# A change to a kernel

A Trainium2 kernel in raw Bass. Each change is traced through the code before it is run; then its result is given, and at the end why.

## The inputs

From the reference program:

~~~python
D_MODEL = 1024
BATCH = 1
SEQ = 1024
DEPTH = 2
DEC_BATCH = 8
DEC_SEQ = 4
PAST_LEN = 1024
PAGE_SIZE = 128
N_MIXERS = 2
N_META = 16
EPS = 1e-6
NEG_INF = -1e30
N_HEADS = 16
HEAD_DIM = D_MODEL // N_HEADS
N_KV_HEADS = 4
GROUP = N_HEADS // N_KV_HEADS
ATT_WIDTH = N_HEADS * HEAD_DIM
KV_WIDTH = N_KV_HEADS * HEAD_DIM
WINDOW = 128
ATT_BLOCK = 128
N_BUCKETS = 32
MAX_DISTANCE = 128
M_PROJ_FACTOR = 2
M_INNER = M_PROJ_FACTOR * D_MODEL
M_HEADS = 4
M_HEAD_DIM = M_INNER // M_HEADS
CONV_WIDTH = 4
MLSTM_CHUNK = 64
kernel_name = 'hybrid_swa_mlstm_meta_decode_step'
~~~

The reference program's inputs, by name, type and shape:

~~~text
x_prompt: float32 [1, 1024, 1024]
x_sample: float32 [8, 4, 1024]
cache_swa_k: float32 [1, 8, 128, 4, 64]
cache_swa_v: float32 [1, 8, 128, 4, 64]
cache_swa_meta_k: float32 [1, 8, 16, 4, 64]
cache_swa_meta_v: float32 [1, 8, 16, 4, 64]
state_mlstm_c: float32 [1, 8, 4, 512, 512]
state_mlstm_n: float32 [1, 8, 4, 512]
state_mlstm_m: float32 [1, 8, 4]
state_mlstm_conv: float32 [1, 8, 3, 2048]
meta_tokens: float32 [16, 1024]
rel_bias: float32 [32, 16]
norm_w: float32 [2, 1024]
swa_w_in: float32 [1, 1024, 2560]
swa_q_norm: float32 [1, 64]
swa_k_norm: float32 [1, 64]
swa_sinks: float32 [1, 16]
swa_w_out: float32 [1, 1024, 1024]
mlstm_w_in: float32 [1, 1024, 6144]
mlstm_conv_w: float32 [1, 4, 2048]
mlstm_conv_b: float32 [1, 2048]
mlstm_wq: float32 [1, 4, 512, 512]
mlstm_wk: float32 [1, 4, 512, 512]
mlstm_wv: float32 [1, 4, 512, 512]
mlstm_w_gates: float32 [1, 6144, 8]
mlstm_b_gates: float32 [1, 8]
mlstm_head_norm: float32 [1, 2048]
mlstm_skip: float32 [1, 2048]
mlstm_w_out: float32 [1, 2048, 1024]
~~~

## The kernel

This version passes the check below. Parts that the changes do not touch are left out, as marked.

~~~python
import numpy as np
import concourse.bass as bass
from concourse import mybir
F32 = mybir.dt.float32
F32R = mybir.dt.float32r
ALU = mybir.AluOpType
ACT = mybir.ActivationFunctionType
AX = mybir.AxisListType
D = 1024
SEQ = 1024
DECB = 8
DECT = 4
META = 16
NH = 16
HD = 64
KVH = 4
WIN = 128
NBK = 32
INNER = 2048
MH = 4
MD = 512
CW = 4
EPS = 1e-6
NEG = -1e30
P = 128
NPR = META + SEQ
NSM = DECB * DECT
T = NPR + NSM
GRP = 360
TP = 3 * GRP
KT = D // P
NBLK = SEQ // WIN
RBAND = 384
RMETA = 144
RROW = RBAND + RMETA + META
KEYS = META + 2 * WIN
# ... lines 37 to 39 left out
class Idx:
    def __init__(self, a, g=0, U=0):
        self.a, self.g, self.U = a, g, U
    @property
    def v(self):
        return self.a + self.g * self.U if self.U else self.a
    def __add__(self, k):
        return Idx(self.a + k, self.g, self.U)
    def div(self, k):
        assert self.U % k == 0
        return self.a // k + self.g * (self.U // k) if self.U else self.a // k
    def mod(self, k):
        assert self.U % k == 0
        return self.a % k
# ... lines 54 to 66 left out
def due(n):
    n = n.v if isinstance(n, Idx) else n
    return max(n, 0) if isinstance(n, int) else n
# ... lines 70 to 75 left out
def diagonal_onehot():
# ... lines 77 to 81 left out
    oh = np.zeros((NBK + 1, RROW), np.float32)
# ... lines 83 to 85 left out
    oh[bucket(dist)[seen], u[seen]] = 1.0
# ... lines 87 to 91 left out
def build(nc, a, o):
    sems = {}
    sem_suffix = ['']
    def sem(name):
        if name not in sems:
            sems[name] = nc.alloc_semaphore(name + sem_suffix[0])
        return sems[name]
    BASE = 1152
    def sb(name, shape, off, dt=F32):
        assert BASE + off + 4 * int(np.prod(shape[1:])) <= 229368, name
        return nc.alloc_sbuf_tensor_at("sb_" + name, shape, dt, offset=BASE + off)
# ... lines 103 to 105 left out
        return bass.AP(tensor=ap.tensor, offset=offset, ap=pattern)
    cur = [0]
    def const(name, shape):
        n = 4 * int(np.prod(shape[1:]))
        t = sb(name, shape, cur[0])
        cur[0] += -(-n // 32) * 32
        return t
    ident = const("ident", [P, P])
    ones = const("ones", [P, P])
    headsum = const("headsum", [P, P])
    epsc = const("epsc", [P, 1])
# ... lines 117 to 120 left out
    normw = vcol[:, 0:16].rearrange("p (l k) -> p l k", l=2)
    hvec = const("hvec", [P, 7, 4])
    convw_h = hvec[:, 0:4, :]
    convb_h, hnorm_h, skip_h = hvec[:, 4, :], hvec[:, 5, :], hvec[:, 6, :]
    relb = const("relb", [NBK + 1, NH])
    onehot_at = cur[0]
    onehot = const("onehot", [NBK + 1, RROW])
    rtab = const("rtab", [NH, RROW])
# ... lines 129 to 136 stand in the diff
    whi = [sb(f"whi{i}", [P, KT * P], WB + (NSLOT + i) * SLOT, F32R) for i in range(NSLOT)]
    wlo = [sb(f"wlo{i}", [P, KT * P], WB + (2 * NSLOT + i) * SLOT, F32R) for i in range(NSLOT)]
    BIG = WB + 3 * NSLOT * SLOT
    TB = -(-4 * TP // 32) * 32
    def tiles(name, n, first, dt=F32):
        return sb(name, [P, n, TP], BIG + first * TB, dt)
    hh, hl = tiles("hh", KT, 0, F32R), tiles("hl", KT, KT, F32R)
    kqv = tiles("kqv", 12, 16)
    gate = tiles("gate", KT, 28)
    xT = tiles("xT", KT, 16)
    M0 = BIG + 28 * TB
# ... lines 148 to 154 stand in the diff
        at[0] += -(-4 * int(np.prod(shape[1:])) // 32) * 32
        assert at[0] <= BIG + 16 * TB
        return t
    bias = abuf("bias", [P, NH, KEYS])
# ... lines 159 to 167 left out
    S0 = [BIG + 36 * TB]
# ... lines 169 to 185 left out
    probS = [sb(f"probS{i}", [P, SKEYS], BIG + 26624 + 640 * i) for i in range(2)]
    pts = [sb(f"pts{i}", [P, 3, P], BIG + 26624 + 1280 + 1536 * i) for i in range(2)]
    sstat = sbuf2("sstat", [P, 2, 6])
# ... lines 189 to 214 stand in the diff
        t = sb(name, shape, R0[0], dt)
        R0[0] += -(-4 * int(np.prod(shape[1:])) // 32) * 32
# ... lines 217 to 274 left out
    ps = [nc.alloc_psum_tensor(f"ps{i}", [P, 3, 512], F32) for i in range(2)]
    pm = [nc.alloc_psum_tensor(f"pm{i}", [P, 512], F32) for i in range(2)]
    xT_d = scratch("xT", [KT, P, TP])
    x1T_d = scratch("x1T", [KT, P, TP])
# ... lines 279 to 290 left out
    def split_hi(act, n, used):
        q = n.mod(NSLOT)
        act.wait_ge(sem(f"w_loaded{q}"), due(16 * n.div(NSLOT) + 16))
        act.wait_ge(sem("ps_full"), due(used))
        act.activation(whi[q][:, :], wraw[q][:, :], ACT.Copy).then_inc(sem("w_hi"), 1)
    def split_lo(dve, n):
        q = n.mod(NSLOT)
        dve.wait_ge(sem("w_hi"), due(n + 1))
        dve.tensor_tensor(wlo[q][:, :], wraw[q][:, :], whi[q][:, :].bitcast(F32), ALU.subtract)\
            .then_inc(sem("w_lo"), 1)
    def product(pe, n, mt, k, c, ah, al, mid=None, made=None):
        q, s = n.mod(NSLOT), mt.mod(2)
        pe.wait_ge(sem("w_lo"), due(n + 1))
        pe.wait_ge(sem(f"ps_free{s}"), due(mt.div(2)))
        H = whi[q][:, :].rearrange("p (k m) -> p k m", k=k)
        L = wlo[q][:, :].rearrange("p (k m) -> p k m", k=k)
        for kk in range(k):
            if made is not None:
                pe.wait_ge(sem("rms_lo"), made + kk + 1)
            for i, (w, x) in enumerate(((H, ah), (H, al), (L, ah))):
                for g in range(3):
                    last = pe.matmul(ps[s][:, g, 0:GRP], w[:, kk, c * P:(c + 1) * P],
                                     x[:, kk, g * GRP:(g + 1) * GRP],
                                     start=(kk == 0 and i == 0), stop=(kk == k - 1 and i == 2))
            if mid is not None:
                mid(kk)
        last.then_inc(sem("ps_full"), 1)
# ... lines 318 to 355 stand in the diff
        act.wait_ge(sem("hn_grp"), due(n))
        act.activation(sq[m.mod(2)][:, 0, :], kqv[:, bass.ds(m.v, 1), :].rearrange("p a c -> p (a c)"), ACT.Square)\
# ... lines 358 to 366 left out
    def hn_act(act, m):
# ... lines 368 to 370 left out
        for g in range(3):
            act.wait_ge(sem("hn_grp"), due(3 * m.v + g + 1))
            act.activation(r[:, 0, g * GRP:(g + 1) * GRP], pm[(3 * m.mod(2) + g) % 2][:, 0:GRP], ACT.Ln,
                           bias=epsc[:, 0:1], scale=1.0 / HD).then_inc(sem("hn_ln"), 1)
# ... lines 375 to 439 left out
        gp.tensor_tensor(x, x, r.to_broadcast([P, 4, 2 * P]), ALU.mult).then_inc(sem("scaled"), 1)
# ... lines 441 to 444 left out
        pe.wait_ge(sem("scaled"), due(s + 1))
# ... lines 446 to 503 left out
    NTT = 9
# ... lines 505 to 579 left out
        for dst, src in ((kc[q], a["cache_swa_k"][0, one]), (vc[q], a["cache_swa_v"][0, one]),
                         (kmt[q], a["cache_swa_meta_k"][0, one]), (vmt[q], a["cache_swa_meta_v"][0, one])):
# ... lines 582 to 621 left out
    def samp_softmax_dve(dve, b):
        q = b.mod(2)
        st = sstat[:, q, :]
# ... lines 625 to 632 left out
    def samp_exp(act, b):
        q = b.mod(2)
        st = sstat[:, q, :]
# ... lines 636 to 663 left out
    def samp_out_dve(dve, b):
        q = b.mod(2)
        st = sstat[:, q, :]
# ... lines 667 to 678 left out
    def samp_gate(dve, b):
        q = b.mod(2)
        dve.wait_ge(sem("sa_ot"), due(b + 1))
        for f in range(2):
            r = slice(64 * f, 64 * f + 64)
            for kv in range(KVH):
                src = pm[q][0:HD, P + 32 * kv:P + 32 * kv + 16].rearrange("d (a f t) -> d a f t", f=2, t=DECT)[:, :, f, :]
# ... lines 686 to 688 left out
    NS0, NS1 = 20, 8
# ... lines 690 to 704 left out
    def turn_dve(dve):
        for n in range(0, len(TURNS), 2):
            dve.wait_ge(sem("tk_turned"), n + 1)
            dst, at_ = turned_token(n)
            dve.tensor_copy(dst, at_).then_inc(sem("tk_copied0"), 1)
    def turn_act(act):
        for n in range(1, len(TURNS), 2):
            act.wait_ge(sem("tk_turned"), n + 1)
            dst, at_ = turned_token(n)
# ... lines 714 to 717 left out
    L1S, L1T = NS0 + NS1, NS0 + NS1
    HS, HT = 18, 24
    w_in1 = a["mlstm_w_in"][0].rearrange("(k p) n -> p k n", p=P)
    def heads(eng, body):
        body(eng, 0)
        with eng.Fori(1, MH - 1) as h:
            body(eng, h)
# ... lines 725 to 731 stand in the diff
        src = w[bass.ds(h, 1)].rearrange("a (k p) n -> p (a k) n", p=P)
        return src[:, :, c:c + 256], 4
    def slot1(h, j):
        return Idx(L1S + j, h, HS)
    def tile1(h, i):
        return Idx(L1T + i, h, HT)
    def tile_of(j):
        return j if j < 12 else 12 + 2 * (j - 12)
    def p1_sp(sp, h):
        for j in range(HS):
            if isinstance(h, int) and h == 0 and j < 3:
                continue
            src, k = p1_source(h, j)
            slot_load(sp, slot1(h, j), src, k)
            if j == 6:
                sp.wait_ge(sem("gate_mm"), 12 * h)
                sp.wait_ge(sem("gate_zero"), 1)
# ... lines 749 to 753 left out
    def p1_store(eng, h, t, which):
        if which == 0:
            eng.wait_ge(sem("ga_done"), 4 * h + t + 1)
            eng.dma_start(ga_d[bass.ds(4 * h + t, 1)].rearrange("a p c -> p (a c)"), st[1][:, 0, :]).then_inc(sem("st1_out"), 16)
        else:
            eng.wait_ge(sem("gb_done"), 4 * h + t + 1)
# ... lines 760 to 782 stand in the diff
                pe.wait_ge(sem("xc_lo"), 4 * h + 4)
            if j == 12:
                pe.wait_ge(sem("xm_lo"), 4 * h + 4)
                pe.wait_ge(sem("wg_in"), 96 * h + 96)
            for c in range(2):
                i = 2 * (j - 12) + c
                product(pe, n, tile1(h, 12 + i), 4, c, ah, al)
# ... lines 790 to 795 stand in the diff
            last = pe.matmul(pm[0][32 * g:32 * g + 2 * MH, 0:GRP], wg[:, i, :], st[i % 3][:, 0, g * GRP:(g + 1) * GRP],
                             start=False, stop=False, skip_group_check=True)
        last.then_inc(sem("gate_mm"), 1)
    def p1_act(act, h):
        def convolved(t):
            act.wait_ge(sem("conv_done"), 4 * h + t + 1)
            act.activation(xc[t % 2][:, 0, :], xc[t % 2][:, 0, :], ACT.Silu).then_inc(sem("xc_done"), 1)
            act.wait_ge(sem("xc_done"), 4 * h + t + 1)
# ... lines 804 to 844 stand in the diff
                act.wait_ge(sem("ps_full"), due(m + 1))
                if i < 3:
                    if i == 0:
                        act.wait_ge(sem("ga_done"), 4 * h + 4)
                    else:
                        act.wait_ge(sem(f"st{b}_out"), 128 * h + 64)
                else:
                    act.wait_ge(sem("gate_mm"), due(12 * h + i - 2))
                    act.wait_ge(sem(f"st{b}_out"), due((64 if b == 0 else 128) * h + (0 if b == 0 else 64) + 16 * (i // 3)))
                act.activation(v3(st[b][:, 0, :]), ps[c][:, :, 0:GRP], ACT.Copy,
                               scale=(MD ** -0.5 if i // 4 == 2 else 1.0)).then_inc(sem("qkv_ev"), 1)
                act.wait_ge(sem("qkv_ev"), 12 * h + i + 1)
                act.sem_inc(sem(f"ps_free{c}"), 1)
# ... lines 858 to 864 stand in the diff
    def p1_dve(dve, h):
        dve.tensor_copy(hvec[:, :, :], vcol[:, 16:P].rearrange("p (w k) -> p w k", k=16)[:, :, bass.ds(4 * h, 4)])\
# ... lines 867 to 900 stand in the diff
                    if w == 0:
                        dve.tensor_scalar(y[:, 0, 0:NPR], x[:, w:w + NPR], cw, convb_h[:, t:t + 1], ALU.mult, ALU.add)
                        last = dve.tensor_scalar(ys, xs[:, :, w:w + DECT], cw, convb_h[:, t:t + 1], ALU.mult, ALU.add)
                    else:
                        dve.wait_ge(sem("conv_step"), due(4 * c + w if isinstance(c, int) else 16 * h + 4 * t + w))
                        dve.scalar_tensor_tensor(y[:, 0, 0:NPR], x[:, w:w + NPR], cw, y[:, 0, 0:NPR], ALU.mult, ALU.add)
                        last = dve.scalar_tensor_tensor(ys, xs[:, :, w:w + DECT], cw, ys, ALU.mult, ALU.add)
                    last.then_inc(sem("conv_step"), 1)
# ... lines 909 to 922 stand in the diff
        return x[:, S1 + at:S1 + at + BS * (DECB - 1) + 1:BS]
# ... lines 924 to 1012 left out
        last = slice(META, META + P * NBLK + 1, P)
# ... lines 1014 to 1098 left out
        for i, src in enumerate((q_d, ga_d, gb_d)):
            sp.dma_start(smin[:, i, :, :], src[bass.ds(4 * h, 4), :, NPR:T].rearrange("k p t -> p k t")).then_inc(sem("smin"), 16)
        for i, src in enumerate((k_d, v_d)):
# ... lines 1102 to 1111 left out
        for i, src in enumerate((q_d, k_d, v_d)):
# ... lines 1113 to 1122 left out
        for i, src in enumerate((ga_d, gb_d)):
# ... lines 1124 to 1653 left out
    def final_sp(sp):
# ... lines 1655 to 1657 left out
        for i in range(NBLK + 1):
            sp.wait_ge(sem("y_ev"), i + 1)
            dst = o["y_prompt"][0, P * i:P * (i + 1), :] if i < NBLK else o["y_sample"].rearrange("b t d -> (b t) d")
# ... lines 1661 to 1669 left out
    with nc.Block() as block:
        @block.sync
        def _(sp):
            for dst, src in ((ident, "c_ident"), (headsum, "c_headsum"), (onehot, "c_onehot"), (headsel, "c_headsel")):
                sp.dma_start(dst[:, :], a[src]).then_inc(sem("consts"), 16)
            sp.dma_start(crow[:, :], a["state_mlstm_conv"][0].rearrange("b w c -> (b w) c")).then_inc(sem("consts"), 16)
            for n in range(NTT):
                sp.wait_ge(sem("xt_t"), due(n - 2))
                for src, r0, nr in input_parts(n):
                    sp.dma_start(xtok[n % 3][r0:r0 + nr, :], src).then_inc(sem(f"xtok{n % 3}"), 16)
            for n in range(3):
# ... lines 1681 to 1687 stand in the diff
                slot_load(sp, Idx(n), w_out0[:, :, (n - NS0) * P:(n - NS0 + 1) * P], KT)
            sp.wait_ge(sem("ps_full"), NS0)
            sp.wait_ge(sem("hn_done"), 2)
            sp.dma_start(ksw[0:64, :, :], kqv[64:128, 0:2, 0:NPR]).then_inc(sem("ks_in"), 16)
            sp.dma_start(ksw[64:128, :, :], kqv[0:64, 0:2, 0:NPR]).then_inc(sem("ks_in"), 16)
# ... lines 1693 to 1702 left out
            sp.wait_ge(sem("g_attn"), 3)
# ... lines 1704 to 1710 left out
            sp.wait_ge(sem("g_attn"), 8)
# ... lines 1712 to 1722 left out
            for name, tok, last, src in (("k", ktok, 1, knew_d), ("v", vtok, NBLK, vnew_d)):
# ... lines 1724 to 1730 left out
                sp.dma_start(cache[:, 0:WIN - DECT, :], old[:, DECT:WIN, :]).then_inc(sem("l0_out"), 16)
            sweep(sp, 0, DECB, 2, lambda b: samp_loads(sp, b), peel=1)
            sp.wait_ge(sem("sa_lo"), 1)
            for j in range(KT):
                n = NS0 + 3 + j
                if n < NS0 + NS1:
# ... lines 1737 to 1747 stand in the diff
            sp.wait_ge(sem("l0_out"), 16 * 8)
        @block.gpsimd
        def _(gp):
            gp.memset(ones[:, :], 1.0).then_inc(sem("g_const"), 1)
            gp.memset(epsc[:, :], EPS).then_inc(sem("g_const"), 1)
# ... lines 1753 to 1758 stand in the diff
            gp.memset(vbd[:, :, :], 0.0).then_inc(sem("g_attn"), 1)
            gp.wait_ge(sem("g_const"), 4)
            gp.wait_ge(sem("g_attn"), 3)
            gp.wait_ge(sem("hn_done"), 10)
            for t in (qsb[0], qsb[1]):
# ... lines 1764 to 1771 stand in the diff
                if not (isinstance(s.v, int) and s.v + 1 >= UNITS):
                    att_scale(gp, s + 1)
                if not (isinstance(s.v, int) and s.v == 0):
                    att_low(gp, s + (-1))
# ... lines 1776 to 1786 stand in the diff
        @block.tensor
        def _(pe):
# ... lines 1789 to 1796 left out
            for n in range(NTT):
                pe.wait_ge(sem(f"xtok{n % 3}"), due(sum(16 * len(input_parts(m)) for m in range(n % 3, n + 1, 3))))
                pe.wait_ge(sem("xt_ev"), due(n - 1))
                r = rows_of[n]
                for j in range(KT):
# ... lines 1802 to 1821 stand in the diff
            pe.wait_ge(sem("hn_ln"), 30)
# ... lines 1823 to 1850 left out
            samp_scores(pe, Idx(0))
            sweep(pe, 0, DECB, 2, samp_step, peel=1, tail=1)
# ... lines 1853 to 1865 stand in the diff
            pe.wait_ge(sem("ps_free1"), (L1T + MH * HT) // 2)
# ... lines 1867 to 1871 left out
        def _(act):
# ... lines 1873 to 1880 left out
                act.dma_start(nrow[1:2, 64 * h:64 * h + 64], a["swa_q_norm"]).then_inc(sem("consts"), 16)
# ... lines 1882 to 1904 stand in the diff
            in_step(Idx(9), 0)
            sweep(act, 10, 2, 6, lambda n: in_step(n, 1), peel=0)
# ... lines 1907 to 1927 left out
            act.wait_ge(sem("sa_gated"), DECB)
# ... lines 1929 to 1938 stand in the diff
            dve.wait_ge(sem("vec_t"), 1)
            dve.tensor_copy(vcol[:, :], pm[0][:, 0:P]).then_inc(sem("vcols"), 1)
            dve.tensor_copy(qkw[:, :], pm[0][:, P:P + 2]).then_inc(sem("vcols"), 1)
            dve.tensor_copy(sinkv[:, 0:1], pm[0][:, 130:131]).then_inc(sem("vcols"), 1)
            dve.tensor_copy(rtab[:, RBAND:RROW], pm[0][0:NH, 160:160 + RROW - RBAND]).then_inc(sem("vcols"), 1)
            dve.tensor_copy(rtab[:, 0:RBAND], pm[1][0:NH, 0:RBAND]).then_inc(sem("vcols"), 1)
            for n in range(NTT):
                dve.wait_ge(sem("xt_t"), due(n + 1))
                r = rows_of[n]
                dve.tensor_copy(xT[:, :, n * P:n * P + r],
# ... lines 1949 to 1967 stand in the diff
            dve.tensor_scalar(sinks[:, 1:2], sinkv[:, 0:1], -1.0, None, ALU.mult).then_inc(sem("nsink"), 1)
# ... lines 1969 to 1996 left out
            dve.tensor_tensor(ol[:, :, NPR:T], ogS[:, :, :], oh[:, :, NPR:T].bitcast(F32), ALU.subtract)\
# ... lines 1998 to 2011 stand in the diff
                dve.wait_ge(sem("tail_t"), due(q + 1))
# ... lines 2013 to 2086 left out
~~~

## The check

Each version is built for the chip and then run in the instruction-level simulator with its race detector on. The run must end, and the outputs must be finite and agree with the reference within bounds. A version can fail by a data race, a semaphore race, a deadlock, NaN or inf, wrong values, a read of memory that it has not written, or a refusal by the build. The simulator fills memory that was never written with NaN and refuses most reads of bytes that still belong to an earlier tile. The race detector takes semaphore waits and drains, with what follows from them, as order. Queue order serves between TensorE's matmuls and transposes, except in the row-tile case below; on another engine it does not order a compute instruction's write after an earlier compute instruction's read, whatever the distance. It also counts as data races, when nothing orders them, two engines on one PSUM bank and 32-partition quadrant, reads included; two matmuls from different row tiles of one tiling mode into one bank and quadrant; and two Pool instructions in which different Q7 cores both read or both write the same 16 partitions, the cores being counted from each operand's start partition. A wait on an engine's compute instruction covers its earlier compute instructions. Most reads of SBUF or PSUM bytes last written under another tensor's name are refused, padding included.

## Change 1, to the kernel above

~~~diff
--- before.py
+++ after.py
@@ -129,8 +129,9 @@
     sinkc = const("sinkc", [NH, 1])
     sinkv = const("sinkv", [P, 1])
     headsel = const("headsel", [NH, P])
-    assert cur[0] <= 10240
-    WB = 10240
+    wg = const("wg", [P, 12, 2 * MH])
+    WB = 8704
+    assert cur[0] <= WB
     NSLOT = 3
     SLOT = KT * P * 4
     wraw = [sb(f"wraw{i}", [P, KT * P], WB + i * SLOT) for i in range(NSLOT)]
@@ -148,7 +149,9 @@
     xtok = [sb(f"xtok{i}", [P, D], M0 + i * 4 * D) for i in range(3)]
     sq = [tiles(f"sq{i}", 1, 36 + i) for i in range(2)]
     rb = [tiles(f"rb{i}", 1, 38 + i) for i in range(2)]
-    hf = [tiles("hf0", 1, 40), tiles("hf1", 1, 34)]
+    xsq = [tiles(f"xsq{k}", 1, 33 + k if k < 7 else 28) for k in range(KT)]
+    RB = 223872
+    rbn = sb("rbn", [P, TP], RB)
     at = [BIG]
     def abuf(name, shape):
         t = sb(name, shape, at[0])
@@ -189,26 +192,27 @@
     obS = [sbuf2(f"obS{i}", [P, 64]) for i in range(2)]
     ogS = sbuf2("ogS", [P, KT, NSM])
     probM = sb("probM", [META, NH, META], BIG + 17408)
-    assert S0[0] <= 229368 - BASE
+    assert S0[0] <= RB
     probMT = sb("probMT", [META, NH, META], BIG + 17408 + 4352)
     oh = tiles("oh", KT, 28, F32R)
     ol = tiles("ol", KT, 18, F32R)
-    x1T = tiles("x1T", KT, 0)
-    xres = [tiles(f"xres{i}", 1, 16 + i) for i in range(2)]
-    h1h, h1l = tiles("h1h", KT, 16, F32R), tiles("h1l", KT, 24, F32R)
-    xmh, xml = tiles("xmh", 4, 0, F32R), tiles("xml", 4, 4, F32R)
-    xch, xcl = tiles("xch", 4, 8, F32R), tiles("xcl", 4, 12, F32R)
+    xres = [tiles(f"xres{i}", 1, (16, 17, 26, 27)[i]) for i in range(4)]
+    acc, acc1 = tiles("acc", 1, 38), tiles("acc1", 1, 39)
+    h1h, h1l = tiles("h1h", KT, 0, F32R), tiles("h1l", KT, 8, F32R)
+    xmh, xml = tiles("xmh", 4, 16, F32R), tiles("xml", 4, 20, F32R)
+    xch, xcl = tiles("xch", 4, 24, F32R), tiles("xcl", 4, 28, F32R)
     sz = [tiles(f"sz{i}", 1, 32 + i) for i in range(2)]
     st = [tiles(f"st{i}", 1, 34 + i) for i in range(3)]
     xc = [tiles(f"xc{i}", 1, 37 + i) for i in range(2)]
     X0 = BIG + 39 * TB
     XPR = CW - 1 + NPR
     xr = [sb(f"xr{i}", [P, XPR + DECB * (CW - 1 + DECT) + 1], X0 + 4416 * i) for i in range(2)]
-    wg = sb("wg", [P, 12, 2 * MH], X0 + 2 * 4416)
+    assert X0 + 2 * 4416 <= RB
     cstate = sb("cstate", [P, 16, DECB * (CW - 1)], onehot_at)
     ctail = sb("ctail", [P, 16, 27], onehot_at + 1536)
     crow = sb("crow", [DECB * (CW - 1), INNER], BIG + 31 * TB)
     orow = sb("orow", [27, INNER], BIG + 8 * TB)
+    x1T = tiles("x1T", KT, 0)
     uh, ul = tiles("uh", 4, 8, F32R), tiles("ul", 4, 12, F32R)
     R0 = [BIG + 16 * TB]
     def rbuf(name, shape, dt=F32):
@@ -318,38 +322,30 @@
     def v3(t):
         return t.rearrange("p (g c) -> p g c", g=3)
     LOG_EXP = "natural_log_exp_and_others"
-    def rms_act(act, src, oh, c0, ready):
+    def norm_high(act, src, high, l, k):
+        act.activation(high[:, k, :], src, ACT.Copy, scale=normw[:, l, k:k + 1]).then_inc(sem("rms_hi"), 1)
+    def norm_low(dve, src, high, low, l, k):
+        dve.wait_ge(sem("rms_hi"), KT * l + k + 1)
+        dve.scalar_tensor_tensor(low[:, k, :], src, normw[:, l, k:k + 1], high[:, k, :].bitcast(F32),
+                                 ALU.mult, ALU.subtract).then_inc(sem("rms_lo"), 1)
+    def norm_sum(pe, total, l, g):
+        pe.wait_ge(sem("sq_sum"), l + 1)
+        if g == 0:
+            pe.wait_ge(sem("ctx_kept"), 1)
+        pe.wait_ge(sem("norm_ln"), due(3 * l + g - 1))
+        pe.matmul(pm[g % 2][:, 0:GRP], ones[:, :], total[:, 0, g * GRP:(g + 1) * GRP], start=True, stop=True)\
+            .then_inc(sem("norm_mm"), 1)
+    def norm_root(act, l):
         act.preload_act_table_set(LOG_EXP)
-        for k in range(KT):
-            act.wait_ge(ready[0], due(ready[1](k)))
-            act.wait_ge(sem("rms_mm"), due(c0 * KT + k - 1))
-            act.activation(sq[k % 2][:, 0, :], src[:, k, :], ACT.Square).then_inc(sem("rms_sq"), 1)
-        act.wait_ge(sem("rms_mm"), due(c0 * KT + KT))
-        act.activation(v3(rb[1][:, 0, :]), ps[0][:, :, 0:GRP], ACT.Ln, bias=epsc[:, 0:1], scale=1.0 / D)\
-            .then_inc(sem("rms_root"), 1)
-        act.wait_ge(sem("rms_root"), due(c0 + 1))
-        act.activation(rb[1][:, 0, :], rb[1][:, 0, :], ACT.Exp, scale=-0.5).then_inc(sem("rms_rec"), 1)
-        for k in range(KT):
-            act.wait_ge(sem("rms_hf"), due(c0 * KT + k + 1))
-            act.activation(oh[:, k, :], hf[k % 2][:, 0, :], ACT.Copy).then_inc(sem("rms_hi"), 1)
-    def rms_pe(pe, c0):
-        for k in range(KT):
-            pe.wait_ge(sem("rms_sq"), due(c0 * KT + k + 1))
-            for g in range(3):
-                last = pe.matmul(ps[0][:, g, 0:GRP], ones[:, :], sq[k % 2][:, 0, g * GRP:(g + 1) * GRP],
-                                 start=(k == 0), stop=(k == KT - 1))
-            last.then_inc(sem("rms_mm"), 1)
-    def rms_dve(dve, src, oh, ol, c0, w):
-        dve.wait_ge(sem("rms_rec"), due(c0 + 1))
-        for k in range(KT + 1):
-            if k < KT:
-                dve.wait_ge(sem("rms_lo"), due(c0 * KT + k - 1))
-                dve.scalar_tensor_tensor(hf[k % 2][:, 0, :], src[:, k, :], normw[:, w, k:k + 1], rb[1][:, 0, :],
-                                         ALU.mult, ALU.mult).then_inc(sem("rms_hf"), 1)
-            if k > 0:
-                dve.wait_ge(sem("rms_hi"), due(c0 * KT + k))
-                dve.tensor_tensor(ol[:, k - 1, :], hf[(k - 1) % 2][:, 0, :], oh[:, k - 1, :].bitcast(F32),
-                                  ALU.subtract).then_inc(sem("rms_lo"), 1)
+        for g in range(3):
+            act.wait_ge(sem("norm_mm"), 3 * l + g + 1)
+            act.activation(rbn[:, g * GRP:(g + 1) * GRP], pm[g % 2][:, 0:GRP], ACT.Ln, bias=epsc[:, 0:1], scale=1.0 / D)\
+                .then_inc(sem("norm_ln"), 1)
+        act.wait_ge(sem("norm_ln"), 3 * l + 3)
+        act.activation(rbn[:, :], rbn[:, :], ACT.Exp, scale=-0.5).then_inc(sem("norm_rec"), 1)
+    def scaled(dve, dst, s, g0, g1):
+        return dve.tensor_tensor(dst, ps[s][:, g0:g1, 0:GRP],
+                                 rbn[:, g0 * GRP:g1 * GRP].rearrange("p (g c) -> p g c", c=GRP), ALU.mult)
     def hn_square(act, m):
         act.wait_ge(sem(f"ps_free{m.mod(2)}"), due(m.div(2) + 1))
         n = 3 * m.a - 3 + 3 * m.g * m.U if m.U else 3 * m.a - 3
@@ -725,7 +721,7 @@
         body(eng, MH - 1)
     def p1_source(h, j):
         if j < 12:
-            off = (INNER, 2 * INNER, 0)[j % 3] + P * (j // 3)
+            off = (0, INNER, 2 * INNER)[j % 3] + P * (j // 3)
             return w_in1[:, :, bass.ds(off + MD * h, P)], KT
         w = a[("mlstm_wv", "mlstm_wq", "mlstm_wk")[(j - 12) // 2]][0]
         c = 256 * (j % 2)
@@ -760,23 +756,33 @@
             eng.dma_start(gb_d[bass.ds(4 * h + t, 1)].rearrange("a p c -> p (a c)"), st[2][:, 0, :]).then_inc(sem("st2_out"), 16)
     def p1_gp(gp, h):
         for t in range(4):
+            x = xr[t % 2]
             gp.wait_ge(sem("ctx_free"), due(4 * h + t - 1))
-            gp.tensor_copy(smp(xr[t % 2])[:, :, 0:CW - 1],
+            gp.tensor_copy(smp(x)[:, :, 0:CW - 1],
                            cstate[:, bass.ds(4 * h + t, 1), :].rearrange("p a (b w) -> p (a b) w", b=DECB))\
                 .then_inc(sem("ctx"), 1)
             gp.wait_ge(sem("xm_in"), 4 * h + t + 1)
             gp.wait_ge(sem("ctx"), 4 * h + t + 1)
             dst = ctail[:, bass.ds(4 * h + t, 1), :].rearrange("p a c -> p (a c)")
-            gp.tensor_copy(dst[:, 0:CW - 1], xr[t % 2][:, NPR:XPR])
+            gp.tensor_copy(dst[:, 0:CW - 1], x[:, NPR:XPR])
             gp.tensor_copy(dst[:, CW - 1:27].rearrange("p (b w) -> p b w", b=DECB),
-                           smp(xr[t % 2])[:, :, DECT:DECT + CW - 1]).then_inc(sem("tail_saved"), 1)
+                           smp(x)[:, :, DECT:DECT + CW - 1]).then_inc(sem("tail_saved"), 1)
+            gp.wait_ge(sem("xm_hi"), 4 * h + t + 1)
+            gp.tensor_tensor(xml[:, t, 0:NPR], x[:, CW - 1:XPR], xmh[:, t, 0:NPR].bitcast(F32), ALU.subtract)
+            gp.tensor_tensor(xml[:, t, NPR:T].rearrange("p (b t) -> p b t", b=DECB), smp(x)[:, :, CW - 1:],
+                             xmh[:, t, NPR:T].bitcast(F32).rearrange("p (b t) -> p b t", b=DECB), ALU.subtract)\
+                .then_inc(sem("xm_lo"), 1)
     def smp(x):
         return x[:, XPR:XPR + DECB * (CW - 1 + DECT)].rearrange("p (b t) -> p b t", b=DECB)
     def p1_pe(pe, h):
         for j in range(HS):
             n = slot1(h, j)
             if j < 12:
-                product(pe, n, tile1(h, j), KT, 0, h1h, h1l, made=KT if isinstance(h, int) and h == 0 and j == 0 else None)
+                if isinstance(h, int) and h == 0 and j == 0:
+                    product(pe, n, tile1(h, j), KT, 0, h1h, h1l, made=KT, mid=lambda kk: norm_mid(pe, 1, acc, kk))
+                    gate_init(pe)
+                else:
+                    product(pe, n, tile1(h, j), KT, 0, h1h, h1l)
                 continue
             ah, al = (xmh, xml) if j < 14 else (xch, xcl)
             if j == 14:
@@ -790,6 +796,19 @@
                 if i > 0:
                     gate_mm(pe, h, i - 1)
         gate_mm(pe, h, 11)
+    def norm_mid(pe, l, total, kk):
+        if kk == 5:
+            norm_sum(pe, total, l, 0)
+            norm_sum(pe, total, l, 1)
+        if kk == 7:
+            norm_sum(pe, total, l, 2)
+    def gate_init(pe):
+        pe.wait_ge(sem("g_conv"), 1)
+        pe.wait_ge(sem("norm_ln"), 6)
+        for g in range(3):
+            last = pe.matmul(pm[0][32 * g:32 * g + 2 * MH, 0:GRP], wg[:, 0, :], acc[:, 0, 0:GRP], start=True, stop=False,
+                             skip_group_check=True)
+        last.then_inc(sem("gate_zero"), 1)
     def gate_mm(pe, h, i):
         pe.wait_ge(sem("qkv_ev"), 12 * h + i + 1)
         for g in range(3):
@@ -804,41 +823,29 @@
             act.activation(xch[:, t, :], xc[t % 2][:, 0, :], ACT.Copy).then_inc(sem("xc_hi"), 1)
         for j in range(HS):
             t, s = j // 3, j % 2
+            K4 = 4 * h + t + 1
             if j < 12:
-                full = ps[s][:, :, 0:GRP]
-                act.wait_ge(sem("ps_full"), due(tile1(h, j) + 1))
+                split_hi(act, slot1(h, j + 3), tile1(h, tile_of(j)) + 1)
                 if j % 3 == 0:
                     if t > 0:
+                        p1_store(act, h, t - 1, 0)
                         p1_store(act, h, t - 1, 1)
-                    act.wait_ge(sem("gb_done"), due(4 * h + t - 1))
-                    act.activation(v3(sz[t % 2][:, 0, :]), full, ACT.Silu).then_inc(sem("sz_done"), 1)
-                    act.wait_ge(sem("sz_done"), 4 * h + t + 1)
-                    act.sem_inc(sem(f"ps_free{s}"), 1)
+                    x = xr[t % 2]
+                    act.wait_ge(sem("xm_in"), K4)
+                    act.activation(xmh[:, t, 0:NPR], x[:, CW - 1:XPR], ACT.Copy)
+                    act.activation(xmh[:, t, NPR:T].rearrange("p (b t) -> p b t", b=DECB), smp(x)[:, :, CW - 1:], ACT.Copy)\
+                        .then_inc(sem("xm_hi"), 1)
+                    convolved(t)
                 elif j % 3 == 1:
-                    act.wait_ge(sem("ga_done"), 4 * h + t)
-                    if t == 0:
-                        act.wait_ge(sem("st0_out"), 64 * h)
-                        act.wait_ge(sem("gate_mm"), 12 * h)
-                    act.activation(v3(st[0][:, 0, :]), full, ACT.Sigmoid).then_inc(sem("sg_done"), 1)
-                    act.wait_ge(sem("sg_done"), 4 * h + t + 1)
-                    act.sem_inc(sem(f"ps_free{s}"), 1)
+                    z = sz[t % 2][:, 0, :]
+                    act.wait_ge(sem("z_in"), K4)
+                    act.activation(z, z, ACT.Silu).then_inc(sem("sz_done"), 1)
                 else:
-                    p1_store(act, h, t, 0)
-                    if t == 0:
-                        act.wait_ge(sem("ps_full"), due(tile1(h, 0)))
-                    act.activation(v3(xmh[:, t, :]), full, ACT.Copy).then_inc(sem("xm_hi"), 1)
-                    act.wait_ge(sem("conv_done"), due(4 * h + t - 1))
-                    act.wait_ge(sem("tail_saved"), due(4 * h + t - 1))
-                    x = xr[t % 2]
-                    act.activation(x[:, CW - 1:CW - 1 + 2 * GRP].rearrange("p (g c) -> p g c", g=2), ps[s][:, 0:2, 0:GRP], ACT.Copy)
-                    act.activation(x[:, CW - 1 + 2 * GRP:XPR], ps[s][:, 2, 0:NPR - 2 * GRP], ACT.Copy)
-                    act.activation(smp(x)[:, :, CW - 1:],
-                                   ps[s][:, 2, NPR - 2 * GRP:T - 2 * GRP].rearrange("p (b t) -> p b t", b=DECB), ACT.Copy)\
-                        .then_inc(sem("xm_in"), 1)
-                split_hi(act, slot1(h, j + 3), tile1(h, tile_of(j)) + 1)
-                if j % 3 == 2 and t < 3:
-                    convolved(t)
+                    act.wait_ge(sem("o_in"), K4)
+                    act.activation(st[0][:, 0, :], st[0][:, 0, :], ACT.Sigmoid).then_inc(sem("sg_done"), 1)
                 continue
+            if j == 12:
+                p1_store(act, h, 3, 0)
             for c in range(2):
                 i = 2 * (j - 12) + c
                 m, b = tile1(h, 12 + i), i % 3
@@ -858,7 +865,6 @@
                 act.dma_start((v_d, q_d, k_d)[i // 4][bass.ds(4 * h + i % 4, 1)].rearrange("a p c -> p (a c)"),
                               st[b][:, 0, :]).then_inc(sem(f"st{b}_out"), 16)
             if j == 12:
-                convolved(3)
                 p1_store(act, h, 3, 1)
             if not (j + 3 >= HS and isinstance(h, int) and h == MH - 1):
                 split_hi(act, slot1(h, j + 3), tile1(h, tile_of(j) + 1) + 1)
@@ -867,34 +873,38 @@
             .then_inc(sem("hvec"), 1)
         dve.wait_ge(sem("hvec"), h + 1)
         for j in range(HS):
-            if j >= 12 or j % 3 != 2:
-                if not (j + 3 >= HS and isinstance(h, int) and h == MH - 1):
-                    split_lo(dve, slot1(h, j + 3))
-            t = j // 3
+            t, s = j // 3, j % 2
+            c = 4 * h + t
+            K4 = 4 * h + t + 1
+            if j < 12:
+                x, y = xr[t % 2], xc[t % 2]
+                dve.wait_ge(sem("ps_full"), due(tile1(h, j) + 1))
+                if j % 3 == 0:
+                    dve.wait_ge(sem("xm_lo"), due(4 * h + t - 1))
+                    scaled(dve, x[:, CW - 1:CW - 1 + 2 * GRP].rearrange("p (g c) -> p g c", g=2), s, 0, 2)
+                    dve.tensor_tensor(x[:, CW - 1 + 2 * GRP:XPR], ps[s][:, 2, 0:NPR - 2 * GRP], rbn[:, 2 * GRP:NPR], ALU.mult)
+                    dve.tensor_tensor(smp(x)[:, :, CW - 1:],
+                                      ps[s][:, 2, NPR - 2 * GRP:T - 2 * GRP].rearrange("p (b t) -> p b t", b=DECB),
+                                      rbn[:, NPR:T].rearrange("p (b t) -> p b t", b=DECB), ALU.mult).then_inc(sem("xm_in"), 1)
+                    dve.wait_ge(sem("xm_in"), K4)
+                    dve.sem_inc(sem(f"ps_free{s}"), 1)
+                elif j % 3 == 1:
+                    scaled(dve, v3(sz[t % 2][:, 0, :]), s, 0, 3).then_inc(sem("z_in"), 1)
+                    dve.wait_ge(sem("z_in"), K4)
+                    dve.sem_inc(sem(f"ps_free{s}"), 1)
+                else:
+                    if t == 0:
+                        dve.wait_ge(sem("st0_out"), 64 * h)
+                        dve.wait_ge(sem("gate_mm"), 12 * h)
+                    scaled(dve, v3(st[0][:, 0, :]), s, 0, 3).then_inc(sem("o_in"), 1)
+                    dve.wait_ge(sem("o_in"), K4)
+                    dve.sem_inc(sem(f"ps_free{s}"), 1)
+            if not (j + 3 >= HS and isinstance(h, int) and h == MH - 1):
+                split_lo(dve, slot1(h, j + 3))
             if j >= 12:
                 continue
-            c = 4 * h + t
-            K4 = 4 * h + t + 1
-            if j % 3 == 1:
-                dve.wait_ge(sem("sg_done"), K4)
-                dve.wait_ge(sem("sz_done"), K4)
-                dve.wait_ge(sem("st1_out"), 128 * h + 16 * t)
-                if t == 0:
-                    dve.wait_ge(sem("gate_mm"), 12 * h)
-                dve.scalar_tensor_tensor(st[1][:, 0, :], st[0][:, 0, :], hnorm_h[:, t:t + 1], sz[t % 2][:, 0, :],
-                                         ALU.mult, ALU.mult).then_inc(sem("ga_done"), 1)
-            if j % 3 == 2:
-                s = j % 2
-                dve.wait_ge(sem("xm_hi"), K4)
-                dve.wait_ge(sem("xm_in"), K4)
+            if j % 3 == 0:
                 dve.wait_ge(sem("ctx"), K4)
-                dve.tensor_tensor(v3(xml[:, t, :]), ps[s][:, :, 0:GRP], v3(xmh[:, t, :].bitcast(F32)), ALU.subtract)\
-                    .then_inc(sem("xm_lo"), 1)
-                dve.wait_ge(sem("xm_lo"), K4)
-                dve.sem_inc(sem(f"ps_free{s}"), 1)
-                split_lo(dve, slot1(h, j + 3))
-                x, y = xr[t % 2], xc[t % 2]
-                dve.wait_ge(sem("xc_lo"), due(4 * h + t - 1))
                 xs, ys = smp(x), y[:, 0, NPR:T].rearrange("p (b t) -> p b t", b=DECB)
                 for w in range(CW):
                     cw = convw_h[:, w, t:t + 1]
@@ -909,14 +919,20 @@
                 dve.wait_ge(sem("conv_step"), 16 * h + 4 * t + 4)
                 dve.sem_inc(sem("conv_done"), 1)
                 dve.sem_inc(sem("ctx_free"), 1)
-                dve.wait_ge(sem("xc_done"), K4)
+            if j % 3 == 1:
+                dve.wait_ge(sem("xc_hi"), K4)
+                dve.tensor_tensor(xcl[:, t, :], y[:, 0, :], xch[:, t, :].bitcast(F32), ALU.subtract).then_inc(sem("xc_lo"), 1)
+                dve.wait_ge(sem("sz_done"), K4)
                 dve.wait_ge(sem("st2_out"), 128 * h + 16 * t)
                 if t == 0:
                     dve.wait_ge(sem("gate_mm"), 12 * h)
                 dve.scalar_tensor_tensor(st[2][:, 0, :], y[:, 0, :], skip_h[:, t:t + 1], sz[t % 2][:, 0, :],
                                          ALU.mult, ALU.mult).then_inc(sem("gb_done"), 1)
-                dve.wait_ge(sem("xc_hi"), K4)
-                dve.tensor_tensor(xcl[:, t, :], y[:, 0, :], xch[:, t, :].bitcast(F32), ALU.subtract).then_inc(sem("xc_lo"), 1)
+            if j % 3 == 2:
+                dve.wait_ge(sem("sg_done"), K4)
+                dve.wait_ge(sem("st1_out"), 128 * h + 16 * t)
+                dve.scalar_tensor_tensor(st[1][:, 0, :], st[0][:, 0, :], hnorm_h[:, t:t + 1], sz[t % 2][:, 0, :],
+                                         ALU.mult, ALU.mult).then_inc(sem("ga_done"), 1)
     S1 = 1 + NPR
     BS = DECT + 1
     def sfirst(x, at=0):
@@ -1681,7 +1697,7 @@
                 slot_load(sp, Idx(n), w_in0[:, :, in_order[n]:in_order[n] + P], KT)
             sp.wait_ge(sem("xt_ev"), NTT)
             for k in range(KT):
-                sp.dma_start(xT_d[k], xT[:, k, :]).then_inc(sem("xT_saved"), 16)
+                sp.dma_start(xT_d[k], xT[:, k, :]).then_inc(sem(f"xT_saved{k}"), 16)
             for n in range(3, NS0):
                 slot_load(sp, Idx(n), w_in0[:, :, in_order[n]:in_order[n] + P], KT)
             for n in range(NS0, NS0 + 3):
@@ -1737,11 +1753,16 @@
                     slot_load(sp, Idx(n), w_out0[:, :, (n - NS0) * P:(n - NS0 + 1) * P], KT)
                 else:
                     slot_load(sp, Idx(n), *p1_source(0, n - NS0 - NS1))
-                sp.wait_ge(sem("x1_done"), due(j - 1))
-                sp.dma_start(xres[j % 2][:, 0, :], xT_d[j]).then_inc(sem(f"xres{j % 2}"), 16)
-            for j in range(KT):
-                sp.wait_ge(sem("x1_done"), due(j + 1))
-                sp.dma_start(x1T_d[j], x1T[:, j, :]).then_inc(sem("x1_saved"), 16)
+                if j >= 4:
+                    sp.wait_ge(sem("rms_lo"), KT + j - 3)
+                    sp.wait_ge(sem("x1_sq"), j - 3)
+                    sp.wait_ge(sem(f"x1_out{j % 4}"), 16)
+                sp.dma_start(xres[j % 4][:, 0, :], xT_d[j]).then_inc(sem(f"xres{j % 4}"), 16)
+                if j >= 1:
+                    sp.wait_ge(sem("x1_done"), j)
+                    sp.dma_start(x1T_d[j - 1], xres[(j - 1) % 4][:, 0, :]).then_inc(sem(f"x1_out{(j - 1) % 4}"), 16)
+            sp.wait_ge(sem("x1_done"), KT)
+            sp.dma_start(x1T_d[KT - 1], xres[(KT - 1) % 4][:, 0, :]).then_inc(sem(f"x1_out{(KT - 1) % 4}"), 16)
             heads(sp, p1_sp)
             for t, c in (("st0_out", 64), ("st1_out", 128), ("st2_out", 128)):
                 sp.wait_ge(sem(t), due(c * MH))
@@ -1753,6 +1774,12 @@
             gp.memset(xT[:, :, T:TP], 0.0).then_inc(sem("g_const"), 1)
             gp.wait_ge(sem("g_const"), 3)
             gp.memset(relb[NBK:NBK + 1, :], NEG).then_inc(sem("g_const"), 1)
+            gp.wait_ge(sem("xt_ev"), NTT)
+            for k in range(4, KT):
+                gp.tensor_tensor(xsq[k][:, 0, :], xT[:, k, :], xT[:, k, :], ALU.mult).then_inc(sem("sq_pool"), 1)
+            for n, (i, j) in enumerate(((4, 5), (6, 7), (4, 6))):
+                gp.wait_ge(sem("sq_pool"), 4 + n)
+                gp.tensor_tensor(xsq[i][:, 0, :], xsq[i][:, 0, :], xsq[j][:, 0, :], ALU.add).then_inc(sem("sq_pool"), 1)
             gp.wait_ge(sem("ps_full"), NS0)
             gp.memset(bias[:, :, 0:P], NEG).then_inc(sem("g_attn"), 1)
             gp.memset(vtok[:, 0, :], 0.0).then_inc(sem("g_attn"), 1)
@@ -1764,8 +1791,7 @@
                 gp.memset(t[:, :, :], 0.0).then_inc(sem("g_attn"), 1)
             gp.wait_ge(sem("g_attn"), 5)
             gp.memset(biasS[:, :], 0.0).then_inc(sem("g_attn"), 1)
-            gp.wait_ge(sem("ps_free0"), NS0 // 2)
-            gp.wait_ge(sem("ps_free1"), NS0 // 2)
+            gp.wait_ge(sem("gate_in"), KT)
             gp.memset(oh[:, :, T:TP].bitcast(F32), 0.0).then_inc(sem("g_attn"), 1)
             gp.memset(ol[:, :, T:TP].bitcast(F32), 0.0).then_inc(sem("g_attn"), 1)
             def att_step(s):
@@ -1776,11 +1802,29 @@
             att_scale(gp, Idx(0))
             sweep(gp, 0, UNITS, 8, att_step, peel=1, tail=1)
             att_low(gp, Idx(UNITS - 1))
-            gp.wait_ge(sem("x1_done"), 1)
             gp.memset(wg[:, :, :], 0.0).then_inc(sem("g_conv"), 1)
+            for j in range(KT):
+                x = xres[j % 4][:, 0, :]
+                gp.wait_ge(sem("x1_done"), j + 1)
+                if j == 0:
+                    gp.tensor_tensor(acc[:, 0, :], x, x, ALU.mult).then_inc(sem("x1_sq"), 1)
+                    continue
+                gp.wait_ge(sem("x1_add"), j - 1)
+                gp.tensor_tensor(acc1[:, 0, :], x, x, ALU.mult).then_inc(sem("x1_sq"), 1)
+                gp.wait_ge(sem("x1_sq"), j + 1)
+                gp.tensor_tensor(acc[:, 0, :], acc[:, 0, :], acc1[:, 0, :], ALU.add).then_inc(sem("x1_add"), 1)
+            gp.wait_ge(sem("x1_add"), KT - 1)
+            gp.sem_inc(sem("sq_sum"), 1)
+            gp.wait_ge(sem("ps_full"), L1T)
+            for i in range(4):
+                gp.wait_ge(sem(f"x1_out{i}"), 32)
             gp.wait_ge(sem("rms_lo"), 2 * KT)
             for i in range(2):
                 gp.memset(xr[i][:, 0:CW - 1], 0.0).then_inc(sem("g_conv"), 1)
+            for x in (xmh, xml):
+                gp.memset(x[:, :, T:TP].bitcast(F32), 0.0).then_inc(sem("g_conv"), 1)
+            gp.wait_ge(sem("norm_mm"), 6)
+            for i in range(2):
                 gp.memset(xc[i][:, 0, T:TP], 0.0).then_inc(sem("g_conv"), 1)
             gp.wait_ge(sem("rel_saved"), 16)
             heads(gp, p1_gp)
@@ -1802,20 +1846,19 @@
                     last = pe.transpose(ps[n % 2][:, j // 4, (j % 4) * P:(j % 4) * P + r],
                                         xtok[n % 3][0:r, j * P:(j + 1) * P], ident[0:r, 0:r])
                 last.then_inc(sem("xt_t"), 1)
-            pe.wait_ge(sem("xt_ev"), NTT)
-            rms_pe(pe, 0)
             pe.wait_ge(sem("vcols"), 5)
             for k in range(16):
                 last = pe.transpose(pm[1][:, 24 * k:24 * k + 24], crow[:, k * P:(k + 1) * P], ident[0:24, 0:24])
             last.then_inc(sem("ctx_t"), 1)
             def in_step(n):
                 hn = None
+                if n.v == 1:
+                    hn = lambda kk: norm_mid(pe, 0, xsq[0], kk)
                 if isinstance(n.v, int) and n.v >= 10:
                     m = n + (-10)
                     hn = lambda kk: hn_pe(pe, m, kk - 3) if 3 <= kk < 6 else None
                 product(pe, n, n, KT, 0, hh, hl, hn, 0 if isinstance(n.v, int) and n.v == 0 else None)
             sweep(pe, 0, 10, 6, in_step, peel=0)
-            pe.wait_ge(sem("ctx_kept"), 1)
             sweep(pe, 10, 10, 6, in_step, peel=0)
             pe.wait_ge(sem("ps_free0"), NS0 // 2)
             pe.wait_ge(sem("ps_free1"), NS0 // 2)
@@ -1853,13 +1896,6 @@
             pe.wait_ge(sem("sa_lo"), 1)
             for n in range(NS0, NS0 + NS1):
                 product(pe, Idx(n), Idx(n), KT, 0, oh, ol)
-            pe.wait_ge(sem("ps_free0"), L1T // 2)
-            rms_pe(pe, 1)
-            pe.wait_ge(sem("g_conv"), 1)
-            for g in range(3):
-                last = pe.matmul(pm[0][32 * g:32 * g + 2 * MH, 0:GRP], wg[:, 0, :], x1T[:, 0, 0:GRP], start=True, stop=False,
-                                 skip_group_check=True)
-            last.then_inc(sem("gate_zero"), 1)
             heads(pe, p1_pe)
             pe.wait_ge(sem("tail_saved"), 16)
             pe.wait_ge(sem("ps_free0"), (L1T + MH * HT) // 2)
@@ -1882,23 +1918,31 @@
             act.dma_start(relb[0:NBK, :], a["rel_bias"]).then_inc(sem("consts"), 16)
             act.dma_start(sinkc[:, :], dram(a["swa_sinks"], 0, [[1, NH], [1, 1]])).then_inc(sem("consts"), 16)
             act.wait_ge(sem("g_const"), 4)
-            for n in range(3):
-                split_hi(act, Idx(n), 0)
-            rms_act(act, xT, hh, 0, (sem("xt_ev"), lambda k: NTT))
-            act.wait_ge(sem("xT_saved"), 16 * KT)
-            act.wait_ge(sem("rms_lo"), KT)
+            act.preload_act_table_set(LOG_EXP)
+            split_hi(act, Idx(0), 0)
+            split_hi(act, Idx(1), 0)
+            act.wait_ge(sem("vcols"), 1)
+            act.wait_ge(sem("xt_ev"), NTT)
+            for k in range(KT):
+                norm_high(act, xT[:, k, :], hh, 0, k)
+                if k == 2:
+                    split_hi(act, Idx(2), 0)
+                if 2 <= k < 6:
+                    act.activation(xsq[k - 2][:, 0, :], xT[:, k - 2, :], ACT.Square).then_inc(sem("sq_act"), 1)
+            norm_root(act, 0)
+            for k in range(KT):
+                act.wait_ge(sem(f"xT_saved{k}"), 16)
             act.wait_ge(sem("vcols"), 5)
             act.dma_start(dram(rel_d, 0, [[HREL, NH], [RROW + 1, P], [1, RROW]]),
                           rtab[:, :].rearrange("h (a u) -> h a u", a=1).to_broadcast([NH, P, RROW])).then_inc(sem("rel_saved"), 16)
             def in_step(n, kind):
                 if kind > 0:
                     hn_act(act, n + (-10))
-                s = n.mod(2)
-                act.wait_ge(sem("ps_full"), due(n + 1))
-                dst = kqv[:, bass.ds(n.v, 1), :] if kind < 2 else gate[:, bass.ds(n.v - 12, 1), :]
-                act.activation(dst.rearrange("p a (g c) -> p (a g) c", g=3), ps[s][:, :, 0:GRP],
-                               ACT.Copy if kind < 2 else ACT.Silu).then_inc(sem(f"ps_free{s}"), 1)
                 split_hi(act, n + 3, n + 1)
+                if kind == 2:
+                    act.wait_ge(sem(f"ps_free{n.mod(2)}"), due(n.div(2) + 1))
+                    g = gate[:, n.v - 12, :]
+                    act.activation(g, g, ACT.Silu).then_inc(sem("gate_in"), 1)
                 if isinstance(n.v, int) and 9 <= n.v < 19:
                     hn_square(act, n + (-9))
             sweep(act, 0, 9, 6, lambda n: in_step(n, 0), peel=0)
@@ -1929,10 +1973,13 @@
             act.activation(oh[:, :, NPR:T], ogS[:, :, :], ACT.Copy).then_inc(sem("sa_hi"), 1)
             for n in range(NS0, NS0 + NS1):
                 split_hi(act, Idx(n + 3), n + 1)
-            rms_act(act, x1T, h1h, 1, (sem("x1_done"), lambda k: k + 1))
-            act.wait_ge(sem("x1_saved"), 16 * KT)
-            act.wait_ge(sem("gate_zero"), 1)
-            act.wait_ge(sem("g_conv"), 5)
+                j = n - NS0
+                act.wait_ge(sem("x1_done"), j + 1)
+                norm_high(act, xres[j % 4][:, 0, :], h1h, 1, j)
+            norm_root(act, 1)
+            for i in range(4):
+                act.wait_ge(sem(f"x1_out{i}"), 32)
+            act.wait_ge(sem("g_conv"), 7)
             heads(act, p1_act)
         @block.vector
         def _(dve):
@@ -1949,19 +1996,35 @@
                                 ps[n % 2][:, 0:2, :].rearrange("p g (j c) -> p (g j) c", c=P)[:, :, 0:r])\
                     .then_inc(sem("xt_ev"), 1)
             dve.wait_ge(sem("vcols"), 5)
-            for n in range(3):
-                split_lo(dve, Idx(n))
-            rms_dve(dve, xT, hh, hl, 0, 0)
+            for k in range(KT):
+                if k in (0, 2, 4):
+                    split_lo(dve, Idx(k // 2))
+                norm_low(dve, xT[:, k, :], hh, hl, 0, k)
             dve.wait_ge(sem("ctx_t"), 1)
             dve.tensor_copy(cstate[:, :, :].rearrange("p k c -> p (k c)"), pm[1][:, 0:384]).then_inc(sem("ctx_kept"), 1)
+            for n, (i, j) in enumerate(((0, 1), (2, 3), (0, 2), (0, 4))):
+                dve.wait_ge(sem("sq_act"), (2, 4, 4, 4)[n])
+                dve.wait_ge(sem("sq_step"), due(n if n > 1 else 0))
+                if j == 4:
+                    dve.wait_ge(sem("sq_pool"), 7)
+                dve.tensor_tensor(xsq[i][:, 0, :], xsq[i][:, 0, :], xsq[j][:, 0, :], ALU.add).then_inc(sem("sq_step"), 1)
+            dve.wait_ge(sem("sq_step"), 4)
+            dve.sem_inc(sem("sq_sum"), 1)
+            dve.wait_ge(sem("norm_rec"), 1)
             def in_step(n):
                 if isinstance(n.v, int) and n.v >= 10:
                     hn_dve(dve, n + (-10))
+                dve.wait_ge(sem("ps_full"), n.v + 1)
+                if n.v < KT:
+                    dve.wait_ge(sem(f"xT_saved{n.v}"), 16)
+                dst = kqv[:, n.v, :] if n.v < 12 else gate[:, n.v - 12, :]
+                scaled(dve, v3(dst), n.mod(2), 0, 3).then_inc(sem(f"ps_free{n.mod(2)}"), 1)
                 split_lo(dve, n + 3)
             sweep(dve, 0, 10, 6, in_step, peel=0)
             sweep(dve, 10, 10, 6, in_step, peel=0)
             dve.wait_ge(sem("g_attn"), 3)
             turn_dve(dve)
+            dve.wait_ge(sem("gate_in"), KT)
             dve.wait_ge(sem("sinkb_in"), 16)
             dve.tensor_scalar(nsink[:, :], sinkb[:, :], -1.0, None, ALU.mult).then_inc(sem("nsink"), 1)
             dve.tensor_copy(sinks[:, 0:1], sinkv[:, 0:1]).then_inc(sem("nsink"), 1)
@@ -1998,14 +2061,15 @@
                 .then_inc(sem("sa_lo"), 1)
             dve.wait_ge(sem("l0_out"), 16 * 8)
             for j in range(KT):
-                split_lo(dve, Idx(NS0 + 3 + j))
+                x = xres[j % 4][:, 0, :]
                 dve.wait_ge(sem("ps_full"), due(NS0 + j + 1))
-                dve.wait_ge(sem(f"xres{j % 2}"), due(16 * (j // 2) + 16))
-                dve.tensor_tensor(v3(x1T[:, j, :]), ps[j % 2][:, :, 0:GRP], v3(xres[j % 2][:, 0, :]), ALU.add)\
-                    .then_inc(sem("x1_done"), 1)
+                dve.wait_ge(sem(f"xres{j % 4}"), due(16 * (j // 4) + 16))
+                dve.tensor_tensor(v3(x), ps[j % 2][:, :, 0:GRP], v3(x), ALU.add).then_inc(sem("x1_done"), 1)
                 dve.wait_ge(sem("x1_done"), due(j + 1))
                 dve.sem_inc(sem(f"ps_free{j % 2}"), 1)
-            rms_dve(dve, x1T, h1h, h1l, 1, 1)
+                norm_low(dve, x, h1h, h1l, 1, j)
+                split_lo(dve, Idx(NS0 + 3 + j))
+            dve.wait_ge(sem("norm_rec"), 2)
             heads(dve, p1_dve)
             dve.wait_ge(sem("ps_full"), L1T + MH * HT)
             for q in range(4):
~~~

### Trace

1. The diff, in order:
- Constants: `wg` becomes a const and `WB` drops to 8704.
- Tiles: `xsq[0..7]` (tiles 33..39 and 28), `rbn` at 223872, four `xres`, `acc`/`acc1` at 38/39. h1 moves to 0..15, xm/xc to 16..31.
- The rms helpers become `norm_high`/`norm_low`/`norm_sum`/`norm_root`/`scaled`.
- p1: column order becomes xm, z, o. Evacuation moves to Vector, and the xm low part to Pool.
- SP: `xT_saved{k}` and the `x1_out{i}` ring.
- Pool: squares and moved memsets.
- PE: norm sums inside products, and `gate_init`.
- ACT/DVE: new prologue, `in_step` and x1 loops.

2. Space. TB = 4320 and BIG = 8704+36864 = 45568. Tile 39 ends at 45568+172800 = 218368. `rbn` ends at 228192, and with BASE 1152 that is 229344 against 229368: it fits. `xr`: X0 = 214048, plus 8832 = 222880, below RB. The printed consts, with a full 512-byte `vcol`, come to about 7.6 KB of 8704. Lines 117 to 120 and the S0 sizes are left out, so those two totals cannot be formed.

3. First norm, high and low. ACT waits `vcols` 1, `xt_ev` 9 and `g_const` 4, so normw, xT and the pad are written. DVE `norm_low` k waits `rms_hi` k+1. `split_lo` at k = 0, 2, 4 handles slots 0, 1, 2. Does slot 2 lock? ACT does `split_hi(2)` after k=2 without needing the DVE, so no.

4. Squares. ACT makes xsq 0..3 and Pool 4..7. Pool sums wait `sq_pool` 4, 5, 6 and end at 7. DVE sums wait `sq_act` 2 then 4, `sq_step` 2 and 3, then `sq_pool` 7. xsq[7] lies on xtok[0], whose transposes precede `xt_ev` 9. crow occupies 31 to 32.9, clear of 33.

5. `norm_sum`, l=0, sits in product n=1. g=0 waits `sq_sum` 1 and `ctx_kept`; g=1 uses pm[1], whose ctx copy is then done; g=2 waits `norm_ln` 1 before reusing pm[0]. Does product 1 need anything from ACT after `norm_root`? It needs w_lo 2, already given at k=2. Product 2 waits `ps_free0` 1, which DVE gives after `norm_rec` 1, so the first norm cannot lock. Product 0 lost PE's `xt_ev` wait, but w_lo 1 comes from DVE after all xt copies.

6. `n.v < KT` and `n.v == 1` need Python integers. The untouched PE test `isinstance(n.v, int) and n.v >= 10` must hold for every n in 10..19 for `hn_ln` to reach 30, so a ten-step sweep with U=6 is unrolled; sweep(0,10,6) has the same form.

7. kqv[n] covers xT[n] for n<8. Readers: SP's DMA by `xT_saved{n}`, ACT by `norm_rec`, Pool by `sq_pool` 7, DVE's own `norm_low` by `rms_lo` then `ps_full`. `hn_square` waits `ps_free` m//2+1, now raised by the DVE write. Gate: Silu waits `ps_free` n//2+1. The oh pad memset waits `gate_in` 8, and DVE waits it before attention. sq/rb overlay xsq 3..6, all drained through `sq_sum` and the norm.

8. x1 ring. j=0..3 load tiles 16, 17, 26, 27. The first two follow `sa_lo`; j=2 also follows x1_done 1, which PE's first output product precedes. At j=4: `rms_lo` 9 covers ACT and DVE reads of xres[0], `x1_sq` 1 covers Pool, and x1_out0 16, issued at j=1, covers the store. At j=7: rms_lo 12, x1_sq 4, x1_out3 issued at j=4. All can be reached, and each x1_out ends at 32. Does moving `split_lo` last starve SP? slot_load(26) at j=3 needs slot 23's split from DVE j=0, whose inputs are loaded: no.

9. Pool sums: j=1 writes acc1, waits x1_sq 2, adds. j=2 waits x1_add 1 before rewriting acc1. j=7 waits x1_add 6 and then x1_sq 8. `sq_sum` 2 follows x1_add 7. PE l=1 waits norm_ln 2, 3, 4, already 3 from l=0. ACT waits norm_mm 4, 5, 6. The two engines raising `sq_sum` are far apart and ordered.

10. Overlays before p1. The xmh/xml pads wait ps_full 28, x1_out 32 and rms_lo 16, and Pool's own reads are drained by x1_sq 8. `xc[1]` is acc: its pad memset waits norm_mm 6, while `gate_init` reads only columns 0:360. The DVE write of xc[1] follows tile 31's product, later on PE. `g_conv` counts 1+2+2+2 = 7, which ACT waits. `gate_init` waits norm_ln 6, so pm[0] is free; its wg is zero and acc finite.

11. p1, xm column. DVE writes 720+320 prompt and 32 sample columns with matching rbn ranges. The wait `xm_lo` 4h+t-1 covers Pool and, through xm_hi, ACT; own conv reads are covered by `conv_step`. Pool writes `ctx` after its xr memsets, and DVE conv waits ctx. At h=0 t=0 xr[0] covers acc1, released through norm_rec 2.

12. The removed `xc_lo` wait protected xc[t%2] from DVE's own reads two steps back. Now DVE waits its own `xm_in` at step t-1, issued after those reads, and the check says such a wait covers earlier instructions. This suspicion closes. The hvec rewrite follows w_hi waits that ACT raises after ga_done 4h+4.

13. Locks in p1. At j%3==0 ACT splits before waiting xm_in, then awaits conv_done; between xm_in and conv_done DVE needs from other engines that split and Pool's ctx only. At j%3==1 DVE awaits xc_hi, then sz_done, both fed. Stores: st1_out 128h+16t is met by ACT's store at the start of tile t. At j=12 store(3,0) comes before i=1's wait of 128h+64, and store(3,1) comes before i=2 at j=13. ps_free parity holds with HT = 24 and L1T = 28.

14. After p1, xm/xc at 16..31 stay live to product 17, where the h1 tiles used to end at j=11. SP waits st*_out totals, which include i=11 of head 3, and DVE waits ps_full at the end. Pool's first write there after heads is in left-out lines. It stays a doubt, not a finding.

15. Values. (x·w) times the weights, scaled afterwards by the column's rbn, equals the former product, as the scale is per token. Ln then Exp(-0.5) is kept. Pads are zero, so rbn there is finite. The Trainium skill lets ACTIVATE take a per-partition scale.

16. The riskiest new access is the xres ring overlay at tiles 16, 17, 26, 27, closed by rms_lo, x1_sq and x1_out together. No printed line fails; the doubts are left-out allocations and Pool's later writes. A pass is forecast.

Verdict before the run: it passes the check (chance of passing: 75 in 100).

### Result

The version passed the check. It also gave the right result on a Trainium2 chip.

## Why change 1 passed

A near version failed with a data race:

~~~text
RaceCondition: Single-core race (core 0)
WRITE(sb_oh_141) without proper synchronization with prior op WRITE(sb_gate_77) which is Activation instruction #109, but this WRITE is only synchronized with Activation instructions through #107.
Prior Instruction I-9622 : ACT Activation wait:S[ps_free1]>=10 out=[dt.float32@sb_gate_77_set+7560:[[8640, 128], [1, 1080]]] in=[dt.float32@sb_gate_77_set+7560:[[8640, 128], [1, 1080]], 0, 1, 0] func=ActivationFunctionType.Silu  update:S[gate_in]++1
Current Instruction I-830 :  PL Memset wait:S[ps_free1]>=10 out=[dt.float32@sb_oh_141_set+1072:[[8640, 128], [1080, 8], [1, 8]]] mode=Const constant=0  update:S[g_attn]++1
~~~

From that version to this one:

~~~diff
--- before.py
+++ after.py
@@ -1792,6 +1792,5 @@
             gp.wait_ge(sem("g_attn"), 5)
             gp.memset(biasS[:, :], 0.0).then_inc(sem("g_attn"), 1)
-            gp.wait_ge(sem("ps_free0"), NS0 // 2)
-            gp.wait_ge(sem("ps_free1"), NS0 // 2)
+            gp.wait_ge(sem("gate_in"), KT)
             gp.memset(oh[:, :, T:TP].bitcast(F32), 0.0).then_inc(sem("g_attn"), 1)
             gp.memset(ol[:, :, T:TP].bitcast(F32), 0.0).then_inc(sem("g_attn"), 1)
@@ -2026,4 +2025,5 @@
             dve.wait_ge(sem("g_attn"), 3)
             turn_dve(dve)
+            dve.wait_ge(sem("gate_in"), KT)
             dve.wait_ge(sem("sinkb_in"), 16)
             dve.tensor_scalar(nsink[:, :], sinkb[:, :], -1.0, None, ALU.mult).then_inc(sem("nsink"), 1)
~~~

The place that could most easily have broken is the gate tiles. `gate` and `oh` both start at tile 28. In the earlier kernel the ScalarE Silu that wrote `gate` itself raised `ps_free`. A Pool wait for `NS0 // 2` = 10 on each `ps_free` semaphore therefore covered every gate write.

After the change VectorE's `scaled(...)` raises `ps_free`, and ScalarE only then runs `act.activation(g, g, ACT.Silu)` in place, raising `gate_in`. A `ps_free` count no longer says that the Silu is finished.

The near version kept the two `ps_free` waits. Its message pairs the Silu at element 7560 = 7 × 1080, the last gate tile (n = 19), with the Pool memset of `oh[:, :, T:TP]` at 1072 = T. Both instructions wait on `ps_free1` >= 10, and the memset is synchronized only through Activation #107, while the Silu is #109.

This version waits `gp.wait_ge(sem("gate_in"), KT)`; eight Silus give exactly 8. The second differing line, the same wait on VectorE after `turn_dve(dve)`, likely orders its later work on those tiles; the message does not name that pair.

The rule comes from the message and the stated check: a wait orders only what its increments follow. No cycle forms, since VectorE raises all twenty `ps_free` counts before it waits for `gate_in`.

The trace in hindsight. Step 7 decided it: "Silu waits `ps_free` n//2+1" and "The oh pad memset waits `gate_in` 8" are the two facts that matter, though it does not say why the old `ps_free` wait had become too weak, and step 16 names the `xres` ring as riskiest instead. The counts hold on recount: 229344 bytes against 229368, `g_conv` 7, `sq_pool` 7, `rms_lo` 9 and 12, `x1_out` 32. Step 6 infers the unrolling of `sweep` from other uses. Steps 2, 14 and 16 leave open the unprinted allocations and Pool's later writes; the passing run settles those for the check.

To carry over. When the increment of a semaphore moves to an earlier instruction on another engine and an in-place step is added after it, recheck every wait on that semaphore that also guarded the buffer now written later, including buffers overlaid on it.
